# A change to a kernel

A Trainium2 kernel in raw Bass. Each change is traced through the code before it is run; then its result is given, and at the end why.

## The inputs

From the reference program:

~~~python
D_MODEL = 1024
BATCH = 1
SEQ = 256
DEPTH = 2
N_MIXERS = 2
N_A = (DEPTH + 1) // 2
N_B = DEPTH // 2
D_FF = 2816
LRU_WIDTH = D_MODEL
LRU_HEADS = 16
LRU_HEAD_DIM = LRU_WIDTH // LRU_HEADS
LRU_C = 8.0
CONV_WIDTH = 4
SG_WIDTH = D_MODEL
SG_HEADS = 8
SG_HEAD_DIM = SG_WIDTH // SG_HEADS
CHUNK = 128
NORM_EPS = 1e-6
N_META = 16
ATT_HEAD_DIM = 64
ATT_HEADS = D_MODEL // ATT_HEAD_DIM
ATT_KV_HEADS = ATT_HEADS // 8
ATT_WIDTH = ATT_HEADS * ATT_HEAD_DIM
ATT_KV_WIDTH = ATT_KV_HEADS * ATT_HEAD_DIM
WINDOW = 128
ATT_BLOCK = 128
ROT_DIM = ATT_HEAD_DIM // 4
ROPE_THETA = 500000.0
M_HEADS = 4
M_V_DIM = D_MODEL // M_HEADS
M_QK_DIM = M_V_DIM // 2
M_WIDTH = M_HEADS * M_V_DIM
M_QK_WIDTH = M_HEADS * M_QK_DIM
CHUNK_2 = 64
CONV_K = 4
MIX_WIDTH = ATT_WIDTH + M_WIDTH
SPLIT_SIZES = (ATT_WIDTH, ATT_KV_WIDTH, ATT_KV_WIDTH, ATT_WIDTH,
               M_QK_WIDTH, M_QK_WIDTH, M_WIDTH, M_HEADS, M_HEADS, M_WIDTH, M_WIDTH)
IN_WIDTH = sum(SPLIT_SIZES)
EPS = 1e-6
def setup_inputs(seed=0):
    out = dict(first_inputs(seed))
    for name, value in second_inputs(seed + 1).items():
        if name != "x":
            out[name + "_2"] = value
    return out
def setup_inputs(seed=0):
    import zlib
    import numpy as np
    out = dict(_drawn_inputs(seed))
    spreads = {}
    factors = {'rec_gate_a_b': 8.0,
     'rec_gate_x_b': 8.0,
     'sg_v_norm': 3.509,
     'norm_g_2': 8.0,
     'attn_q_norm_g_2': 8.0,
     'attn_k_norm_g_2': 8.0,
     'attn_sink_2': 8.0,
     'mlstm_conv_b_2': 46.096,
     'mlstm_b_i_2': 64.0,
     'mlstm_out_norm_g_2': 8.0}
    for name, (base, spread) in spreads.items():
        noise = np.random.default_rng([zlib.crc32(name.encode()), seed]).standard_normal(out[name].shape)
        drawn = base * np.exp(spread * noise) if base else spread * noise
        out[name] = __import__('jax').numpy.asarray(drawn.astype(out[name].dtype))
    for name, factor in factors.items():
        out[name] = (out[name] * factor).astype(out[name].dtype)
    return out
~~~

## The kernel

This version passes the check below. Parts that the changes do not touch are left out, as marked.

~~~python
import numpy as np
import concourse.bass as bass
from concourse import mybir
from contextlib import ExitStack
P = 128
D = 1024
NC8 = D // P
SEQ = 256
META = 16
L = META + SEQ
FF = 2816
NF = FF // P
DEPTH = 2
KU = 4
CU = 256
RING = 4
LEAD = 3
EPS = 1e-6
NEG = -1e30
BIG = 1e30
# ... lines 21 to 27 stand in the diff
TAIL = 16
FULL = 80
VZ = 5 * DH
NR = 2 * (NC8 + 1)
# ... lines 32 to 38 stand in the diff
    CONST_AT[_n] = _at
    _at += _w
CONST_ALL = _at
def constants():
    c = {n: np.zeros((P, w), np.float32) for n, w in CONST_W.items()}
    i = np.arange(P)
    c["ident"][i, i] = 1
    c["tri"][:] = i[:, None] <= i[None, :]
    def hidden(q, k):
        return ~((k <= q) & ((k < META) | (q - k < P)))
    c["amask"][:, :P] = NEG * hidden(i[:, None], i[None])
    c["amask"][:, P:] = NEG * hidden(P + i[:, None], np.arange(2 * P)[None])
# ... lines 51 to 60 stand in the diff
    for hd in range(ATT_H):
        r = hd % 2 * DH + hd % 8 // 2 * TAIL
        c["tail_head"][r:r + TAIL, hd] = 1
    inv = (500000.0 ** (-np.arange(0, ROT, 2, dtype=np.float32) / ROT)).astype(np.float32)
    ang = np.arange(L, dtype=np.float32)[None] * inv[:, None]
    c["cos"][:] = 1
# ... lines 67 to 80 stand in the diff
        PAR[_n] = (_t, _r, _k)
        _r += _k
EIGHT_TILES = ("rec_out", "sg_out")
PE_ADDS = ("rec_out",)
def plan():
    units, pairs, phases = [], [], {}
    def phase(name, src, layer, rows, cols):
        ub, pb = len(units), len(pairs)
# ... lines 89 to 95 left out
        both = [(p, kn) for p in range(len(cols)) for kn in ks]
        if name in EIGHT_TILES:
            both.sort(key=lambda b: b[1][0])
# ... lines 99 to 127 left out
    _, pb, npairs = PHASES[name]
# ... lines 129 to 189 left out
def build_stack(nc: bass.Bass, consts, x, ffn1_norm, ffn1_w_in, ffn1_w_out, mix_norm, ffn2_norm, ffn2_w_in, ffn2_w_out,
# ... lines 191 to 196 left out
    MUL, ADD, SUB, MAX, MIN = ALU.mult, ALU.add, ALU.subtract, ALU.max, ALU.min
# ... lines 198 to 201 left out
    with ExitStack() as ctx:
        def sb(name, shape, dt=fp32):
            return ctx.enter_context(nc.sbuf_tensor(name, shape, dt))
        def sem(name):
            return ctx.enter_context(nc.semaphore(name))
# ... lines 207 to 218 left out
        par_rows = sb("par_rows", [P, 2, P])
# ... lines 220 to 234 left out
        bank = [ctx.enter_context(nc.psum_tensor(f"bank{i}", [P, 512], fp32)) for i in range(8)]
        ffn_b = pre[:, :, 3:3 + SEQ]
        def cst(name, rows=P):
            return con[0:rows, CONST_AT[name]:CONST_AT[name] + CONST_W[name]]
        ident, tri = cst("ident"), cst("tri")
# ... lines 240 to 245 left out
        def pcol(name, k, rows=P):
            t, r, _ = PAR[name]
            return par[0:rows, t, r + k:r + k + 1]
        at = [0]
        def region(slots, width=L):
            o = at[0]
            at[0] += slots * width
            assert at[0] <= WORK_SLOTS * L, at[0]
            return work[:, o:o + slots * width].rearrange("p (c n) -> p c n", n=width)
# ... lines 255 to 261 left out
        ws_raw, ws_t, bs_all = region(NC8, P), region(NC8, P), region(NC8, P)
        at[0] = mixer_at
        sg_u, sg_v, sg_s = (region(NC8, SEQ) for _ in range(3))
        v_tok = region(2, D)
        sg_r = region(8, 2)
        at[0] = 0
        q = region(NC8)
        qk_at = at[0]
        qk = region(NC8)
        k_att, k_swap, v_att = region(1)[:, 0], region(1)[:, 0], region(1)[:, 0]
        mv = region(NC8)
        mvt = region(3, D)
        prob = region(2, AW)
        score = region(2, MW)
        norm_at = at[0]
        norms = region(4, NT * NR)
        pt = region(2, AW)
        own_at = at[0]
# ... lines 280 to 286 stand in the diff
        qsq = score[:, :, 0:L]
        qc, qs = pt[:, :, 0:L], prob[:, :, 0:L]
        r_t = region(1)[:, 0]
        att_s = region(12, 4)
        g_row = region(6)
# ... lines 292 to 297 stand in the diff
        pt_at = norm_at - MW
        def wide_qk(c, a):
            return work[:, qk_at + c * L + a:qk_at + c * L + a + FULL]
        def wide_pt(at_):
            return work[:, pt_at + at_:pt_at + at_ + FULL]
        n_sq = pt[:, :, 0:L]
        gate_x, gate_t = prob[:, :, 0:L], region(2)
        exp_b, m_b = gate_t[:, 0, :], gate_t[:, 1, :]
        g_x2 = cos_g
        sinks = sb("sinks", [P, DEPTH * ATT_H])
        sink_tail = sb("sink_tail", [P, 2 * DEPTH])
        neg_sinks = sb("neg_sinks", [P, DEPTH * ATT_H])
# ... lines 310 to 312 left out
        meta_t_x = k_att[:, 0:NC8 * META]
        xrow = work[:, 0:3 * D].rearrange("p (t n) -> p t n", n=D)
        orow = work[:, 0:2 * D].rearrange("p (t n) -> p t n", n=D)
        w_loaded = [sem(f"w_loaded{i}") for i in range(RING)]
        hi_made = sem("hi_made")
        lo_made = sem("lo_made")
        unit_done = sem("unit_done")
        first_done = sem("first_done")
        tile_read = sem("tile_read")
        act_hi = sem("act_hi")
        act_ready = sem("act_ready")
        act_new = sem("act_new")
        silu_done, gate_scaled, low_copied, halves_added = (
            sem(n) for n in ("silu_done", "gate_scaled", "low_copied", "halves_added"))
        meta_loaded, meta_t, meta_read, padded = (sem(n) for n in ("meta_loaded", "meta_t", "meta_read", "padded"))
        par_loaded, con_loaded, blk_loaded, sg_loaded, first_par = (
            sem(n) for n in ("par_loaded", "con_loaded", "blk_loaded", "sg_loaded", "first_par"))
        x_loaded = [sem(f"x_loaded{half}") for half in range(2)]
        ones_set, zero_set, cleared = sem("ones_set"), sem("zero_set"), sem("cleared")
        par_t, par_ready, xt_done, xt_read, xt_late, x_squared, h_squared, sq_added = (
            sem(n) for n in ("par_t", "par_ready", "xt_done", "xt_read", "xt_late", "x_squared", "h_squared", "sq_added"))
        sq_done, last_sq, sum_done, rms_done = sem("sq_done"), sem("last_sq"), sem("sum_done"), sem("rms_done")
        pool_ch, dch, ach = sem("pool_ch"), sem("dch"), sem("ach")
        meta_x, meta_hi, fin_sq, fin_sum, final_r, h_final = (
            sem(n) for n in ("meta_x", "meta_hi", "fin_sq", "fin_sum", "final_r", "h_final"))
        decay_e, decay_v = sem("decay_e"), sem("decay_v")
        conv_new, gates_mm, gates_sig, gated_in, ax_new, a2_new, mult2, mult_new = (
            sem(n) for n in ("conv_new", "gates_mm", "gates_sig", "gated_in", "ax_new", "a2_new", "mult2", "mult_new"))
        rec_gelu, rec_bx, scanned, conv_tap0, gate_one = (
            sem(n) for n in ("rec_gelu", "rec_bx", "scanned", "conv_tap0", "gate_one"))
# ... lines 343 to 350 stand in the diff
        kx_mm, kx_read, k_swapped = sem("kx_mm"), sem("kx_read"), sem("k_swapped")
        s_mm, s_max, s_exp, s_rec, s_prob0, s_prob = (
            sem(n) for n in ("s_mm", "s_max", "s_exp", "s_rec", "s_prob0", "s_prob"))
        s_tr, s_pt, s_pv, s_out = sem("s_tr"), sem("s_pt"), sem("s_pv"), sem("s_out")
        g_nx, g_e, g_cm, g_exp = sem("g_nx"), sem("g_e"), sem("g_cm"), sem("g_exp")
        tap0, conv2_new, qk_tanh, qk_new, mt_tr, mt_read = (
            sem(n) for n in ("tap0", "conv2_new", "qk_tanh", "qk_new", "mt_tr", "mt_read"))
        m_qk, m_arg_new, m_exp_new, m_pt_new = (
            sem(n) for n in ("m_qk", "m_arg_new", "m_exp_new", "m_pt_new"))
        m_num, m_sq, m_den, m_ms, ms_read = sem("m_num"), sem("m_sq"), sem("m_den"), sem("m_ms"), sem("ms_read")
        cum_loaded, floor_loaded, rows_stored = sem("cum_loaded"), sem("floor_loaded"), sem("rows_stored")
        gate_rows = nc.dram_tensor("gate_rows", (DEPTH, M_H, 2, L), fp32, kind="Internal").ap()
        m_dsq, m_root, m_sb, m_hm, m_taken = sem("m_dsq"), sem("m_root"), sem("m_sb"), sem("m_hm"), sem("m_taken")
        gate_act, ot_tr, stored = sem("gate_act"), sem("ot_tr"), sem("stored")
        ot_read = [sem(f"ot_read{g}") for g in range(4)]
# ... lines 366 to 388 left out
        def _(sp):
            t, r, k = PAR["ffn1_norm"]
            sp.dma_start(par_rows[r:r + k, t, :], ffn1_norm.rearrange("l (c p) -> (l c) p", p=P)).then_inc(first_par, 16)
            sp.dma_start(con[:, 0:P], consts[:, 0:P]).then_inc(con_loaded, 16)
            rows = dict(ffn1_norm=ffn1_norm, ffn2_norm=ffn2_norm, mix_norm=mix_norm,
# ... lines 394 to 402 left out
            def parameters():
                for n, src in srcs.items():
                    t, r, k = PAR[n]
                    sp.dma_start(par_rows[r:r + k, t, :], src).then_inc(par_loaded, 16)
                for n, src in (("attn_q_norm_g_2", attn_q_norm_g_2), ("attn_k_norm_g_2", attn_k_norm_g_2)):
# ... lines 408 to 413 stand in the diff
                    sp.wait_ge(lo_made, wait)
                sp.dma_start(raw[:, U % RING, 0:n, :], src).then_inc(w_loaded[U % RING], 16)
            small = [(ws_raw[:, :, :], sg_w_s[0].rearrange("h p q -> p h q")),
                     (bs_all[:, :, :], sg_b_s[0].rearrange("(o h) p -> o h p", o=1).broadcast_to((P, NC8, P))),
                     (sinks[:, :], attn_sink_2.rearrange("(o l) h -> o (l h)", o=1).broadcast_to((P, DEPTH * ATT_H)))]
            for g, src in enumerate((mlstm_b_i_2, mlstm_b_f_2)):
                small.append((gbias[:, g * DEPTH:(g + 1) * DEPTH], src.rearrange("l h -> h l")))
            for l in range(DEPTH):
                heads = attn_sink_2[l].rearrange("(g c e) -> g e c", g=2, e=2)
                for g in range(2):
                    for e in range(2):
                        src = heads[g, e].rearrange("(c o) -> c o", o=1).broadcast_to((4, TAIL))
                        dst = sink_tail[e * DH:(e + 1) * DH, 2 * l + g:2 * l + g + 1]
                        for c in range(4):
                            small.append((dst[c * TAIL:(c + 1) * TAIL, :], src[c:c + 1, :].rearrange("c t -> t c")))
            small.append((con[:, P:CONST_ALL], consts[:, P:CONST_ALL]))
            assert 16 * len(small) == SG_LOADS
            def straight(name, first=0):
                ub, pb, npairs = PHASES[name]
                for p in range(first, npairs):
                    for U in units_before(name, p):
                        src, l, k0, n, c0 = UNITS[U]
                        a = dram[src][l]
                        if name == "out01":
                            for dst, s_ in small[2 * (U - ub):2 * (U - ub) + 2]:
                                sp.dma_start(dst, s_).then_inc(sg_loaded, 16)
                        if name.startswith("mif"):
                            sp.wait_ge(lo_made, U - RING + 1)
# ... lines 442 to 448 left out
            def gate_up(name):
# ... lines 450 to 454 left out
                if ub == 0:
                    sp.dma_start(xrow[0:META, 2, :], meta_2).then_inc(meta_loaded, 16)
# ... lines 457 to 461 left out
            sp.wait_ge(zero_set, 1)
# ... lines 463 to 480 left out
            for g, (c0, n, ts) in enumerate(OUT_GROUPS):
                sp.wait_ge(ot_read[g], 1)
                for t in ts:
                    cols = slice(c0 * P, (c0 + n) * P)
                    sp.dma_start(out[0, t * P:(t + 1) * P, cols], orow[:, t, cols]).then_inc(stored, 16)
            sp.wait_ge(stored, 16 * 6)
# ... lines 487 to 494 left out
        def _(pe):
            mm = nc.tensor.matmul
# ... lines 497 to 502 left out
            def unit(U, k0, n, pair, npair_off, xs, N, first, last, ready, off, tiles=2, wide_x=False,
# ... lines 504 to 507 left out
                def bank_free(m):
                    T = 2 * pair + m
                    if T in BANK_OF:
# ... lines 511 to 513 left out
                        if BANK_OF[T] < 4:
                            pe.wait_ge(tile_read, T - 7)
                    elif T in FIRST_BANK and isinstance(off, int) and off == 0:
                        pe.wait_ge(tile_read, T - 7)
                    elif not isinstance(off, int):
                        pe.wait_ge(halves_added, TURNED[T] - 3 + tile_off(off))
                    elif not (T - 3 + off // 2 <= 0):
                        pe.wait_ge(tile_read, T - 3 + tile_off(off))
# ... lines 522 to 556 left out
            def norm_sum(n, T0):
                pe.wait_ge(sq_done, n)
                if n not in ACT_SQUARED:
                    mm(bank[4][:, T0:L], ones[:, :], sumsq[:, T0:L], start=True, stop=True).then_inc(sum_done, 1)
# ... lines 561 to 563 left out
                mm(bank[4][:, T0:L], ones[:, :], rms[:, T0:L], start=False, stop=True).then_inc(sum_done, 1)
# ... lines 565 to 601 left out
            nc.tensor.transpose(bank[0][:, 0:16], par_rows[0:16, 0, :], ident[0:16, 0:16]).then_inc(par_t, 1)
            pe.wait_ge(par_ready, 1)
            for c in range(NC8):
                if c % 4 == 0:
                    pe.wait_ge(x_loaded[c // 4], 32)
                for t in range(2):
                    i_ = nc.tensor.transpose(bank[c][:, t * P:(t + 1) * P], xrow[:, t, c * P:(c + 1) * P], ident)
# ... lines 609 to 611 left out
            def sum_of_x():
                pe.wait_ge(x_squared, 2)
                pe.wait_ge(xt_late, 4)
                for t in range(2):
                    i_ = mm(bank[4][:, META + t * P:META + (t + 1) * P], x_sums[:, t:t + 1].broadcast_to((P, P)), ident,
# ... lines 617 to 623 stand in the diff
                    i_ = nc.tensor.transpose(bank[6][:, c * META:(c + 1) * META], xrow[0:META, 2, c * P:(c + 1) * P],
                                             ident[0:META, 0:META])
                i_.then_inc(meta_t, 1)
                for t in range(2):
                    rows = sum(k for (tt, _, k) in PAR.values() if tt == t)
                    i_ = nc.tensor.transpose(bank[5][:, t * P:t * P + rows], par_rows[0:rows, t, :], ident[0:rows, 0:rows])
# ... lines 630 to 632 left out
            def gate_products(p):
                for c in (2 * p, 2 * p + 1):
# ... lines 635 to 637 left out
                    mm(bank[4 + c % 4][:, 0:SEQ], blocks_a[:, c, :], rec_x[:, c, :], start=True, stop=True)
                    mm(bank[4 + c % 4][:, SEQ:2 * SEQ], blocks_x[:, c, :], rec_x[:, c, :], start=True,
# ... lines 640 to 701 left out
            def rows_of(g, pb):
                c0, n, ts = OUT_GROUPS[g]
                pe.wait_ge(tile_read, 2 * pb + c0 + n)
# ... lines 705 to 709 left out
            k_pad = ((k_up[:, 0, :], k_swap), (k_up[:, 1, :], k_att))
            def v_pad(g, e, t):
                at_ = DH + 2 * DH * g - DH * e
                return va_z[:, t, at_:at_ + P]
            for l in range(DEPTH):
                I0 = len(ITEMS) * l
                def turn(c):
                    n = 9 * l + c
                    if c == 0:
# ... lines 719 to 721 left out
                        for t, (a, b) in enumerate(LT):
                            w = max(b - a, FULL)
                            mm(bank[4][0:w, 3 * NR + t:3 * NR + t + 1], rms_wide[:, a:a + w], ident[:, 0:1], start=True, stop=True)
                    pe.wait_ge(qsq_new, n + 1)
                    for t, (a, b) in enumerate(LT):
                        at = NR * t + 2 * c
# ... lines 728 to 741 stand in the diff
                        mm(bank[7][:, 0:L], cst("k_rows"), r_t, start=True, stop=True)
                        mm(bank[7][:, L:L + NR], cst("tail_rows"), norms[:, 3, 2 * NR:3 * NR], start=True,
                           stop=True).then_inc(rt_mm, 1)
                        return
                    pe.wait_ge(rs_new, l + 1)
                    for t, (a, b) in enumerate(LT):
                        i_ = tr(bank[4][0:NR, P + a:P + b], norms[0:b - a, 3, NR * t:NR * (t + 1)], ident[0:b - a, 0:b - a])
                    i_.then_inc(rt_mm, 1)
                def kx():
                    pe.wait_ge(q_ready, 9 * (l + 1))
                    for t, (a, b) in enumerate(LT):
                        tr(bank[5][0:b - a, t * P:(t + 1) * P], v_att[:, a:b], ident)
                    pe.wait_ge(g_exp, l + 1)
                    for t, (a, b) in enumerate(LT):
                        for w, r in enumerate((3,)):
                            at = 3 * P + 8 * t + 4 * w
                            i_ = tr(bank[5][0:b - a, at:at + 4], g_row[0:4, r, a:b], ident[0:4, 0:4])
                    i_.then_inc(kx_mm, 1)
                def att(v):
# ... lines 761 to 811 left out
                def mvt_chunk(c):
                    n = NC8 * l + c
                    pe.wait_ge(tile_read, 2 * PHASES[f"mv{l}"][1] + c + 1)
# ... lines 815 to 819 left out
                def ml(hd, stage):
# ... lines 821 to 833 left out
                    if stage == 1:
# ... lines 835 to 840 left out
                        for w in range(2):
                            for t, (a, b) in enumerate(LT):
                                at = (2 * hd + w) * P
                                mm(bank[6 + w][:, a:L], mvt[:, t, at:at + P], m_pt[:, MOFF[t]:MOFF[t] + L - a],
                                   start=t == 0, stop=t == 2)
                        for t, (a, b) in enumerate(LT):
                            i_ = mm(bank[4][:, a:L], ones[:, :], m_pt[:, MOFF[t]:MOFF[t] + L - a], start=t == 0, stop=t == 2)
                        i_.then_inc(m_num, 1)
                    if stage == 2:
                        pe.wait_ge(m_sq, n + 1)
# ... lines 851 to 857 stand in the diff
                    if l == 0 and u[0] == 1:
                        pe.wait_ge(fin_sum, 1)
                        mm(bank[5][:, 0:L], ones[:, :], fin_sum_t, start=True, stop=False)
                        pe.wait_ge(fin_sq, NC8)
                        mm(bank[5][:, 0:L], ones[:, :], mv[:, NC8 - 1, :], start=False, stop=False)
                        pe.wait_ge(sq_done, 6)
                        mm(bank[5][:, 0:L], epsc[:, 0:1].broadcast_to((P, P)), sumsq[:, 0:L], start=False,
                           stop=True).then_inc(sum_done, 1)
                        mm(bank[4][:, META:L], ones[:, :], sumsq[:, META:L], start=True, stop=True).then_inc(sum_done, 1)
# ... lines 867 to 869 left out
                    for kind, n in steps[early(steps):]:
                        do[kind](n)
                    u[0] += 1
                def early(steps):
                    return int([k for k, _ in steps[0:2]] == ["att", "att"])
# ... lines 875 to 897 left out
        def _(act):
# ... lines 899 to 934 left out
            def low_half(pr, m, i):
# ... lines 936 to 939 left out
                T = 2 * pr + m
                b = FIRST_BANK.get(T, T % 4) if isinstance(i, int) else T % 4
                nc.scalar.copy(ffn_b[:, m, :], bank[b][:, SEQ:2 * SEQ]).then_inc(low_copied, 1)
            def gate_turn(pb, ub, i, first=None):
# ... lines 944 to 955 left out
                for m in range(2):
                    act.wait_ge(tile_read, 2 * pb + m + 1 + o4)
# ... lines 958 to 962 left out
                for m in range(2):
                    act.wait_ge(tile_read, 2 * pb + 2 + m + 1 + o4)
                    if isinstance(i, int):
                        dst = xview(y_hi, 2 * i + m, SEQ)
                    else:
                        dst = y_hi[:, bass.ds(i * (2 * SEQ) + m * SEQ, SEQ)]
                        act.wait_ge(tile_read, 1)
                    nc.scalar.copy(dst, ffn_h[:, m, :]).then_inc(act_hi, 1)
# ... lines 971 to 975 left out
            def out_phase(name, g, N=SEQ, T0=META, before=None, sq=False, split=None, second=None):
                ub, pb, npairs = PHASES[name]
                for p in range(npairs):
# ... lines 979 to 988 left out
                    if name in PE_ADDS:
                        for m in range(2):
                            T = 2 * (pb + p) + m
# ... lines 992 to 995 left out
                            nc.scalar.copy(h[:, 2 * p + m, META:L], bank[BANK_OF[T]][:, 0:SEQ]).then_inc(tile_read, 1)
                    for m in range(2):
                        c = 2 * p + m
                        act.wait_ge(tile_read, 2 * (pb + p) + m + 1)
# ... lines 1000 to 1010 left out
            for half in range(2):
                cols = slice(half * 4 * P, (half + 1) * 4 * P)
                for t in range(2):
                    act.dma_start(xrow[:, t, cols], x[0, t * P:(t + 1) * P, cols]).then_inc(x_loaded[half], 16)
# ... lines 1015 to 1044 left out
            def taps0(p):
                for c in (2 * p, 2 * p + 1):
                    act.wait_ge(tile_read, 2 * pb + c + 1)
                    activation(rec_x[:, c, :], rec_p[:, c, 0:SEQ], ACT.Identity, scale=pcol("rec_conv_w", c),
                               bias=pcol("rec_conv_b", c)).then_inc(conv_tap0, 1)
# ... lines 1050 to 1077 left out
            def gelu(c, n):
                act.wait_ge(tile_read, 2 * (pb + 4) + c + n)
# ... lines 1080 to 1124 left out
            for p in range(4):
# ... lines 1126 to 1128 left out
                for m in range(2):
                    c = 2 * p + m
                    act.wait_ge(tile_read, 2 * pb + c + 1)
# ... lines 1132 to 1137 left out
            for p in range(4):
# ... lines 1139 to 1146 left out
                for m in range(2):
                    c = 2 * p + m
                    act.wait_ge(tile_read, 2 * pb + c + 1)
                    activation(sg_u[:, c, :], sg_u[:, c, :], ACT.Gelu_apprx_tanh).then_inc(sg_gelu, 1)
            out_phase("sg_out", lambda c: pcol("ffn2_norm", NC8 + c), before=lambda: upper2(range(6, 8)))
            in_phase("in12", 5)
            def final_split(c):
# ... lines 1154 to 1159 left out
                activation(mv[:, c, META:L], h[:, c, META:L], ACT.Square, scale=pcol("final_norm", c)).then_inc(fin_sq, 1)
            out_phase("out12", None, split=final_split)
            for l in range(DEPTH):
                I0 = len(ITEMS) * l
                T0 = META if l == DEPTH - 1 else 0
                def raw_tile(pr, m, dst, N):
                    act.wait_ge(tile_read, 2 * pr + m)
                    if m == 0:
                        act.wait_ge(first_done, FIRSTS[pr] + 1)
# ... lines 1169 to 1174 stand in the diff
                    act.wait_ge(tile_read, 2 * PHASES[f"kv{l}"][1] + 1 if c == 0 else 2 * PHASES[f"aq{l}"][1] + c)
                    if n >= 2:
                        act.wait_ge(turn_mm, n - 1)
                    if c == 0 and l:
                        act.wait_ge(m_hm, M_H * l)
                    activation(qsq[:, n % 2, :], src, ACT.Square).then_inc(qsq_new, 1)
# ... lines 1181 to 1186 left out
                def rt(step):
# ... lines 1188 to 1191 left out
                    act.wait_ge(q_ready, 9 * (l + 1))
# ... lines 1193 to 1198 left out
                def kx():
                    act.wait_ge(k_ready, l + 1)
                    act.wait_ge(padded, l + 2)
                    nc.scalar.copy(k_swap[DH:P, :], k_att[0:DH, :])
                    nc.scalar.copy(k_up[0:DH, 1, :], k_att[DH:P, :]).then_inc(k_swapped, 1)
                def att(v):
                    if 2 <= v <= len(ITEMS) + 1:
# ... lines 1206 to 1210 left out
                        dst = pt[:, v % 2, :]
# ... lines 1212 to 1237 left out
                def silu(c):
# ... lines 1239 to 1241 left out
                    activation(gate_t[:, c % 2, :], qk[:, c, :], ACT.Tanh, scale=0.5).then_inc(qk_tanh, 1)
# ... lines 1243 to 1288 left out
                do = dict(turn=turn, turned=nothing, rt=rt, kx=lambda n: kx(), att=att,
# ... lines 1290 to 1300 left out
                for ph in STREAM:
                    pb = PHASES[f"{ph}{l}"][1]
                    for p in range(PHASES[f"{ph}{l}"][2]):
                        for j, (U, _, _) in enumerate(units_of(pb + p)):
# ... lines 1305 to 1309 left out
                                steps = []
                            if later:
                                gate_chunks(*later)
                                later = None
                            if u == 1:
# ... lines 1315 to 1320 stand in the diff
                                activation(rms[:, 0:L], bank[5][:, 0:L], ACT.Sqrt, scale=1.0 / D,
                                           bias=eps_sq[:, 0:1]).then_inc(rms_done, 1)
                                act.wait_ge(sum_done, 8)
                                activation(sq[:, META:L], bank[4][:, META:L], ACT.Sqrt, scale=1.0 / D,
                                           bias=epsc[:, 0:1]).then_inc(rms_done, 1)
                            if u == 0 and l == 1:
                                root(8, 0)
                            if u == 3:
                                turn(0)
# ... lines 1330 to 1333 left out
                                cum_to_all(l, 0)
                                floor_to_all(l, 0)
                            if u == RS_AT:
                                roots()
                            if j == 1:
                                T = 2 * (pb + p)
# ... lines 1340 to 1345 stand in the diff
                                if ph == "mqk" and p == 0:
                                    act.wait_ge(g_cm, l + 1)
                                    activation(g_row[0:4, 5, :], g_row[0:4, 5, :], ACT.Exp, scale=-2.0).then_inc(g_exp, 1)
                                    act.wait_ge(g_exp, l + 1)
                                    act.dma_start(gate_rows[l], g_row[0:4, 4:6, :]).then_inc(rows_stored, 16)
                                if ph == "mqk":
                                    for m in range(2):
                                        c = 2 * p + m
                                        act.wait_ge(tile_read, T + m + 1)
                                        activation(qk[:, c, :], pre[:, m, 0:L], ACT.Identity,
                                                   scale=pcol("mlstm_conv_w_2", l * 4 * NC8 + c),
                                                   bias=pcol("mlstm_conv_b_2", l * NC8 + c)).then_inc(tap0, 1)
                                if ph == "mo":
                                    for m in range(2):
                                        act.wait_ge(tile_read, T + m + 1)
                                        activation(mv[:, 2 * p + m, T0:L], mv[:, 2 * p + m, T0:L], ACT.Tanh,
                                                   scale=0.5).then_inc(gate_act, 1)
                                if ph in ("ag", "mg"):
                                    for m in range(2):
                                        act.wait_ge(tile_read, T + m + 1)
# ... lines 1366 to 1378 left out
        def _(pool):
# ... lines 1380 to 1382 left out
            TT = nc.gpsimd.tensor_tensor
# ... lines 1384 to 1414 left out
            def h_squares(n, name, T0):
# ... lines 1416 to 1421 left out
                if name in EIGHT_TILES:
                    b = EIGHT_TILES.index(name)
                    for c in range(1, NC8):
# ... lines 1425 to 1428 left out
                        TT(sumsq[:, T0:L], part, squared[c % 2][:, T0:L], ADD).then_inc(
                            sq_added if c < NC8 - 1 else sq_done, 1)
                    return
                squares(lambda c: h[:, c, T0:L], lambda c: pool.wait_ge(tile_read, 2 * pb + c + 1), T0, sq_done,
                        NC8 - (n in ACT_SQUARED), gained_squares if n == 6 else None)
            def gate_scale(f):
                def turn(i):
# ... lines 1436 to 1464 left out
            pool.wait_ge(tile_read, 2 * PHASES["in12"][1])
# ... lines 1466 to 1480 left out
            for l in range(DEPTH):
                I0 = len(ITEMS) * l
                def att(v):
                    if 1 <= v <= len(ITEMS):
# ... lines 1485 to 1488 left out
                        TS = nc.gpsimd.tensor_scalar
                        pool.wait_ge(s_rec, n + 1)
                        if hd is None:
                            TS(pr[:, P:L], pr[:, P:L], rec[:, 0:1], None, MUL).then_inc(s_prob, 1)
                        else:
                            TS(pr[:, P:AW], pr[:, P:AW], rec[:, 1:2], None, MUL).then_inc(s_prob, 1)
                def turn(c):
                    n = 9 * l + c
                    src = k_att if c == 0 else q[:, c - 1, :]
                    pool.wait_ge(tile_read, 2 * PHASES[f"kv{l}"][1] + 1 if c == 0 else 2 * PHASES[f"aq{l}"][1] + c)
                    if c == 0:
                        pool.wait_ge(cos_ready, l + 1)
                        if l:
                            pool.wait_ge(m_hm, M_H * l)
# ... lines 1503 to 1509 stand in the diff
                        pool.wait_ge(rs_new, l + 1)
                        nc.gpsimd.memset(k_up[:, :, :], 0.0).then_inc(padded, 1)
                for u in range(STREAM_UNITS):
                    for kind, n in VISITS[u]:
                        if kind in ("att", "turn"):
                            dict(att=att, turn=turn)[kind](n)
                if l == 0:
                    pool.wait_ge(final_r, 1)
                    for c in range(NC8):
                        link(nc.gpsimd.tensor_scalar(h[:, c, META:L], h[:, c, META:L], pcol("final_norm", c), None, MUL))
# ... lines 1520 to 1523 left out
        def _(dve):
            V = nc.vector
            TT, TS, STT = V.tensor_tensor, V.tensor_scalar, V.scalar_tensor_tensor
# ... lines 1527 to 1562 left out
            def scaled(pr, m, dst, N, T0, off=0):
                wait_tile(pr, m, off)
                TT(dst, tile(pr, m, N), rstd[:, T0:L], MUL).then_inc(tile_read, 1)
            def gate_turn(pb, ub, i, f, count, first=None):
# ... lines 1567 to 1576 left out
                for m in range(2):
                    dve.wait_ge(low_copied, 44 * f + m + 1 + 4 * i)
                    TT(ffn_t[:, m, :], tile(pb, m, SEQ), ffn_b[:, m, :], ADD).then_inc(halves_added, 1)
                if halves:
                    inverse(first, META)
                for m in range(2):
                    dve.wait_ge(halves_added, 44 * f + m + 1 + 4 * i)
                    TT(ffn_t[:, m, :], ffn_t[:, m, :], rstd[:, META:L], MUL).then_inc(tile_read, 1)
                for U in range(ub + early, ub + 4):
                    split_w(U + LEAD, o)
                for m in range(2):
                    dve.wait_ge(low_copied, 44 * f + m + 3 + 4 * i)
                    T = 2 * (pb + 1) + m
                    up = bank[FIRST_BANK.get(T, T % 4) if isinstance(i, int) else T % 4]
                    TT(ffn_h[:, m, :], up[:, 0:SEQ], ffn_b[:, m, :], ADD).then_inc(halves_added, 1)
                for m in range(2):
                    dve.wait_ge(halves_added, 44 * f + m + 3 + 4 * i)
                    dve.wait_ge(gate_scaled, 22 * f + m + 1 + 2 * i)
                    TT(ffn_h[:, m, :], ffn_h[:, m, :], ffn_r[:, m, :], MUL).then_inc(tile_read, 1)
# ... lines 1596 to 1609 left out
            def out_phase(name, g, count, half=0.5, N=SEQ, T0=META, before=None, split=None, second=None):
                ub, pb, npairs = PHASES[name]
                for p in range(npairs):
# ... lines 1613 to 1619 left out
                    if name in EIGHT_TILES:
                        for m in range(2) if name not in PE_ADDS else ():
                            c = 2 * p + m
                            wait_tile(pb + p, m)
                            STT(out=h[:, c, T0:L], in0=tile(pb + p, m, N), scalar=half, in1=h[:, c, T0:L], op0=MUL,
                                op1=ADD).then_inc(tile_read, 1)
                        for m in range(2):
                            c = 2 * p + m
                            dve.wait_ge(tile_read, 2 * (pb + p) + m + 1)
                            split_x(x_lo, x_hi, c, N, h[:, c, T0:L], count + c, g(c))
                        continue
                    for m in range(2):
# ... lines 1632 to 1636 left out
                        STT(out=h[:, c, T0:L], in0=tile(pb + p, m, N), scalar=half, in1=h[:, c, T0:L], op0=MUL,
                            op1=ADD).then_inc(tile_read, 1)
# ... lines 1639 to 1686 left out
            def decays_of_lambda(unit):
# ... lines 1688 to 1693 left out
                if unit == 13:
# ... lines 1695 to 1700 left out
                    TS(decay[:, 3, :], decay[:, 9, :], 4.0, None, MUL).then_inc(decay_v, 1)
# ... lines 1702 to 1725 left out
            def scans(cs):
# ... lines 1727 to 1730 left out
                for c in cs:
                    dve.wait_ge(rec_bx, c + 1)
                    V.tensor_tensor_scan(rec_g[:, c, :], rec_a[:, c, :], rec_x[:, c, :], 0.0, MUL, ADD).then_inc(scanned, 1)
# ... lines 1734 to 1742 left out
            for p in range(8):
                for j, (U, _, _) in enumerate(units_of(pb + p)):
# ... lines 1745 to 1752 left out
                    if r in (2, 4):
                        dve.wait_ge(tile_read, 2 * pb + r)
# ... lines 1755 to 1764 left out
                    if j == 1:
# ... lines 1766 to 1768 left out
                        if p in (2, 3):
                            dve.wait_ge(tile_read, 2 * (pb + p) + 2)
# ... lines 1771 to 1799 left out
            for g in range(4):
                t, c0 = g // 2, 4 * (g % 2)
                dve.wait_ge(vt_tr, g + 1)
                TS(v_tok[:, t, c0 * P:(c0 + 4) * P], bank[5 + g % 3][:, :], sg_r[:, 1, t:t + 1], None, MUL).then_inc(vt_read, 1)
# ... lines 1804 to 1853 left out
            def rsqrt(y, x, t):
                i32 = mybir.dt.int32
                link(TS(y.bitcast(i32), x.bitcast(i32), 1, None, ALU.logical_shift_right))
                link(TS(y.bitcast(i32), y.bitcast(i32), -1, 0x5F3759DF, MUL, ADD))
                for _ in range(3):
                    link(TT(t, y, y, MUL))
                    link(STT(out=t, in0=t, scalar=-0.5, in1=x, op0=MUL, op1=MUL))
                    link(STT(out=y, in0=t, scalar=1.5, in1=y, op0=ADD, op1=MUL))
            for l in range(DEPTH):
                I0 = len(ITEMS) * l
                narrow = l == DEPTH - 1
                T0 = META if narrow else 0
                def tables():
                    gq, gk = pcol("attn_q_norm_g_2", l), pcol("attn_k_norm_g_2", l)
                    sc = DH ** -0.5
                    if l:
# ... lines 1870 to 1877 stand in the diff
                    if l:
                        dve.wait_ge(m_hm, M_H * l)
                    TT(g_row[0:4, 3, :], b0[0:4, 0:L], rstd[0:4, :], MUL)
                    link(TT(g_row[0:4, 0, :], b0[32:36, 0:L], rstd[32:36, :], MUL))
                    TS(g_row[0:4, 3, :], g_row[0:4, 3, :], gbias[:, l:l + 1], None, ADD)
                    link(TS(g_row[0:4, 0, :], g_row[0:4, 0, :], gbias[:, DEPTH + l:DEPTH + l + 1], None, ADD))
                    V.tensor_copy(g_row[0:1, 4, 0:1], g_row[0:1, 0, 0:1]).then_inc(tile_read, 2)
                    STT(out=g_row[0:4, 1, :], in0=g_row[0:4, 0, :], scalar=-1.0, in1=g_row[0:4, 0, :], op0=MUL,
                        op1=MIN).then_inc(g_nx, 1)
                def forget_rows(part):
# ... lines 1888 to 1894 left out
                    link(V.tensor_tensor_scan(g_row[0:4, 2, :], g_row[0:4, 0, :], g_row[0:4, 1, :], 0.0, MUL, ADD))
                    link(TT(g_row[0:4, 3, :], g_row[0:4, 3, :], g_row[0:4, 2, :], SUB))
                    link(V.tensor_tensor_scan(g_row[0:4, 4, :], g_row[0:4, 3, :], g_row[0:4, 3, :], 0.0, MAX, MAX))
                    link(TT(g_row[0:4, 5, :], g_row[0:4, 2, :], g_row[0:4, 4, :], ADD))
                    TS(g_row[0:4, 5, :], g_row[0:4, 5, :], M_MIN, None, MAX).then_inc(g_cm, 1)
                def rs():
                    dve.wait_ge(roots_new, l + 1)
                    link(V.reciprocal(norms[:, 3, :], norms[:, 0, :]))
                    TS(norms[:, 2, :], norms[:, 3, :], -1.0, None, MUL).then_inc(rs_new, 1)
                def token_eps():
                    at = 3 * NR
                    dve.wait_ge(turn_mm, 9 * (l + 1))
                    TS(eps_t[:, 0:2], bank[4][:, at:at + 2], EPS, None, MUL)
                    link(TS(eps_t[0:TAIL, 2:3], bank[4][0:TAIL, at + 2:at + 3], EPS, None, MUL))
                    TT(eps_t[:, 0:2], eps_t[:, 0:2], bank[4][:, at:at + 2], MUL)
                    TT(eps_t[0:TAIL, 2:3], eps_t[0:TAIL, 2:3], bank[4][0:TAIL, at + 2:at + 3], MUL).then_inc(eps_new, 1)
# ... lines 1911 to 1918 stand in the diff
                    link(TT(tail_t, bank[7][:, L + 2:L + NR], cst("tail_head"), MUL))
                    link(V.tensor_reduce(tail_r[:, 0:2], tail_t.rearrange("p (g n) -> p g n", g=2), mybir.AxisListType.X, ADD))
                    TS(tail_r[:, 2:4], tail_r[:, 0:2], -1.0, None, MUL)
                def kx():
                    dve.wait_ge(kx_mm, l + 1)
                    dve.wait_ge(padded, l + 2)
                    V.tensor_copy(k_up[0:DH, 0, :], k_att[0:DH, :])
                    for t, (a, b) in enumerate(LT):
                        i_ = V.tensor_copy(va_z[0:b - a, t, DH:VZ].rearrange("p (g n) -> p g n", n=P)[:, :, 0:DH],
                                           bank[5][0:b - a, t * P:(t + 1) * P].rearrange("p (g n) -> p g n", n=DH))
                    dve.wait_ge(k_swapped, l + 1)
                    link(i_)
                    V.memset(k_att[0:DH, :], 0.0)
                    V.tensor_copy(g_tok[:, 0:2, :], bank[5][:, 3 * P:3 * P + 16].rearrange("p (t n) -> p t n", n=8)[:, :, 0:4])
                    V.tensor_copy(g_tok[0:TAIL, 2, :], bank[5][0:TAIL, 3 * P + 16:3 * P + 20]).then_inc(kx_read, 1)
                def att(v):
                    if v < len(ITEMS):
# ... lines 1936 to 1942 left out
                        if hd is None:
                            link(V.tensor_tensor_reduce(s[:, 0:L], bank[4][:, 0:L], cst("tmask"), 1.0, NEG, ADD, MAX, mx[:, 0:1]))
                            TS(nm[:, 0:1], mx[:, 0:1], tail_r[:, 2 + g:3 + g], neg_tail[:, 2 * l + g:2 * l + g + 1], MUL, MIN).then_inc(s_max, 1)
# ... lines 1946 to 1955 left out
                    if v >= 3:
                        g, hd = ITEMS[v - 3]
                        n = I0 + v - 3
                        if hd is None:
                            dve.wait_ge(s_pv, n + 1)
                            V.tensor_copy(q[:, 4 * g:4 * g + 4, 2 * P:L],
                                          bank[7][:, 0:DH].rearrange("p (c t) -> p c t", t=TAIL)).then_inc(s_out, 1)
# ... lines 1963 to 1965 left out
                def silued(c):
                    dve.wait_ge(qk_tanh, NC8 * l + c + 1)
                    STT(out=qk[:, c, :], in0=gate_t[:, c % 2, :], scalar=1.0, in1=qk[:, c, :], op0=ADD, op1=MUL).then_inc(qk_new, 1)
                def att_later(v):
                    if v < len(ITEMS):
# ... lines 1971 to 1976 left out
                        TS(pr, pr, att_s[:, 8 + i, 0:1], None, MUL).then_inc(s_prob0, 1)
# ... lines 1978 to 2010 left out
                def ml_later(hd, stage):
# ... lines 2012 to 2027 left out
                    if stage == 2:
                        dve.wait_ge(m_ms, n + 1)
                        dve.wait_ge(m_den, n + 1)
                        STT(out=d_max, in0=d_max, scalar=256 * EPS, in1=bank[5][:, 0:L], op0=MUL, op1=ADD).then_inc(ms_read, 1)
# ... lines 2032 to 2084 left out
                do = dict(turn=nothing, turned=turn, rt=lambda n: rt() if n else None, kx=lambda n: kx(), att=att,
                          silu=nothing, silued=silued, mvt=nothing, ml=lambda hs: ml(*hs))
                do_later = dict(att=att_later, ml=lambda hs: ml_later(*hs))
                def tiles(ph, p, pr):
                    if ph == "kv":
                        dve.wait_ge(tile_read, 2 * pr + 1)
# ... lines 2091 to 2096 left out
                    if ph == "mqk":
                        dve.wait_ge(tile_read, 2 * pr)
# ... lines 2099 to 2218 left out
~~~

## The check

Each version is built for the chip and then run in the instruction-level simulator with its race detector on. The run must end, and the outputs must be finite and agree with the reference within bounds. A version can fail by a data race, a semaphore race, a deadlock, NaN or inf, wrong values, a read of memory that it has not written, or a refusal by the build. The simulator fills memory that was never written with NaN and refuses most reads of bytes that still belong to an earlier tile.

## Change 1, to the kernel above

~~~diff
--- before.py
+++ after.py
@@ -21,7 +21,7 @@
 ATT_H, DH, M_H, QK_D = 16, 64, 4, 128
 ROT = 16
 M_MIN = -41.0
-WORK_SLOTS = 65
+WORK_SLOTS = 67
 AW = 3 * P
 LT = [(0, 128), (128, 256), (256, 272)]
 NT = len(LT)
@@ -32,7 +32,7 @@
 MOFF = [0, L, L + (L - 128)]
 MW = MOFF[2] + 16
 C_AQ, C_KV, C_AG, C_MQK, C_MV, C_MIF, C_MO, C_MG = 0, 1024, 1280, 2304, 3328, 4352, 4360, 5384
-CONST_W = dict(ident=P, tri=P, amask=AW, tmask=L, mmask=P, rot=P, head_mean=2, cos=L, sin=L, k_rows=P, tail_rows=P, tail_head=ATT_H)
+CONST_W = dict(ident=P, tri=P, amask=AW, tmask=L, mmask=P, head_mean=2, cos=L, sin=L, k_rows=P, tail_rows=P, tail_head=ATT_H)
 CONST_AT = {}
 _at = 0
 for _n, _w in CONST_W.items():
@@ -51,10 +51,6 @@
     c["tmask"][:] = NEG * hidden(2 * P + i[:, None] % TAIL, np.arange(L)[None])
     c["mmask"][:] = BIG * (i[None] < i[:, None])
     half = ROT // 2
-    for h0 in (0, DH):
-        for d in range(half):
-            c["rot"][h0 + half + d, h0 + d] = -1
-            c["rot"][h0 + d, h0 + half + d] = 1
     c["head_mean"][i, i // DH] = 1.0 / DH
     c["k_rows"][i // DH, i] = 1
     c["tail_rows"][i % TAIL, i] = 1
@@ -67,14 +63,14 @@
     for h0 in (0, DH):
         for k in (0, half):
             c["cos"][h0 + k:h0 + k + half] = np.cos(ang)
-            c["sin"][h0 + k:h0 + k + half] = np.sin(ang)
+            c["sin"][h0 + k:h0 + k + half] = np.sin(ang) * (1 if k else -1)
     return np.concatenate([c[n] for n in CONST_W], 1)
 PAR = {}
 for _t, _rows in enumerate([
     [("ffn1_norm", 16), ("ffn2_norm", 16), ("mix_norm", 16), ("final_norm", 8), ("rec_conv_w", 32), ("rec_conv_b", 8),
      ("rec_gate_a_b", 8), ("rec_gate_x_b", 8), ("rec_lambda", 8), ("sg_v_norm", 8)],
     [("norm_g_2", 16), ("mlstm_conv_w_2", 64), ("mlstm_conv_b_2", 16), ("mlstm_out_norm_g_2", 16),
-     ("attn_q_norm_g_2", 2), ("attn_k_norm_g_2", 2)],
+     ("attn_q_norm_g_2", 2), ("attn_k_norm_g_2", 2), ("attn_q_crossed", 2), ("attn_k_crossed", 2)],
 ]):
     _r = 0
     for _n, _k in _rows:
@@ -280,7 +276,7 @@
         va_z = region(3, VZ)
         q_tail = region(2, P)
         cos_g = region(2)
-        rot_g = region(2, P)
+        sin_g = region(2)
         tail_r = region(1, 4)[:, 0]
         tail_t = region(1, ATT_H)[:, 0]
         eps_t = region(1, 4)[:, 0]
@@ -292,6 +288,7 @@
         g_tok = region(3, 4)
         s_b = work[:, own_at:own_at + L]
         cum_row, floor_row = g_row[:, 0, :], g_row[:, 1, :]
+        crossed_k, crossed_q = qk[:, NC8 - 1, :], mv
         d_max, d_root = (work[:, own_at + k * L:own_at + (k + 1) * L] for k in (1, 2))
         k_up = cos_g
         m_arg, m_pt = score[:, 0, :], score[:, 1, :]
@@ -343,8 +340,8 @@
         sg_gelu, sg_sqs, sg_sum, sg_rms = sem("sg_gelu"), sem("sg_sqs"), sem("sg_sum"), sem("sg_rms")
         ws_tr, ws_read, vt_tr, vt_read, sg_mm, sg_read = (
             sem(n) for n in ("ws_tr", "ws_read", "vt_tr", "vt_read", "sg_mm", "sg_read"))
-        cos_ready, qsq_new, qc_new, turn_mm, rot_mm, q_ready = (
-            sem(n) for n in ("cos_ready", "qsq_new", "qc_new", "turn_mm", "rot_mm", "q_ready"))
+        cos_ready, qsq_new, qc_new, turn_mm, crossed, q_ready = (
+            sem(n) for n in ("cos_ready", "qsq_new", "qc_new", "turn_mm", "crossed", "q_ready"))
         rs_new, rt_mm, rt_read, k_ready, tail_new = (
             sem(n) for n in ("rs_new", "rt_mm", "rt_read", "k_ready", "tail_new"))
         eps_new, roots_new = sem("eps_new"), sem("roots_new")
@@ -408,6 +405,13 @@
                     t, r, k = PAR[n]
                     for e in range(2):
                         sp.dma_start(par_rows[r:r + k, t, e * DH:(e + 1) * DH], src).then_inc(par_loaded, 16)
+                half = ROT // 2
+                for n, src in (("attn_q_crossed", attn_q_norm_g_2), ("attn_k_crossed", attn_k_norm_g_2)):
+                    t, r, k = PAR[n]
+                    both = par_rows[r:r + k, t, :].rearrange("l (e d) -> l e d", e=2)
+                    for a, b, w in ((0, half, half), (half, 0, half), (ROT, ROT, DH - ROT)):
+                        g = src[:, b:b + w].rearrange("l (o d) -> l o d", o=1).broadcast_to((k, 2, w))
+                        sp.dma_start(both[:, :, a:a + w], g).then_inc(par_loaded, 16)
             def load(U, src, wait):
                 n = UNITS[U][3]
                 if wait is not None:
@@ -617,7 +621,7 @@
                             start=True, stop=True)
                 i_.then_inc(sum_done, 1)
             def parameters():
-                pe.wait_ge(par_loaded, 16 * 17)
+                pe.wait_ge(par_loaded, 16 * 23)
                 pe.wait_ge(xt_late, 4)
                 pe.wait_ge(meta_loaded, 16)
                 for c in range(NC8):
@@ -728,14 +732,6 @@
                         w = max(b - a, FULL)
                         i_ = mm(bank[4][0:w, at:at + 2], score[:, n % 2, a:a + w], cst("head_mean"), start=True, stop=True)
                     i_.then_inc(turn_mm, 1)
-                def turned(c):
-                    n = 9 * l + c
-                    pe.wait_ge(qc_new, n + 1)
-                    pe.wait_ge(cos_ready, l + 1)
-                    if c >= 2:
-                        pe.wait_ge(q_ready, n - 1)
-                    mm(bank[5 + n % 2][:, 0:L], rot_g[:, 0 if c else 1, :], qs[:, n % 2, :], start=True,
-                       stop=True).then_inc(rot_mm, 1)
                 def rt(step):
                     if step:
                         pe.wait_ge(rt_read, l + 1)
@@ -851,7 +847,7 @@
                         for w in range(2):
                             i_ = mm(bank[5][:, 0:L], ones[:, :], n_sq[:, w, :], start=w == 0, stop=w == 1)
                         i_.then_inc(m_ms, 1)
-                do = dict(turn=turn, turned=turned, rt=rt, kx=lambda n: kx(), att=att,
+                do = dict(turn=turn, turned=lambda n: None, rt=rt, kx=lambda n: kx(), att=att,
                           silu=lambda n: None, silued=lambda n: None, mvt=mvt_chunk, ml=lambda hs: ml(*hs))
                 u = [0]
                 def visits(j):
@@ -1169,6 +1165,12 @@
                     else:
                         act.wait_ge(unit_done, units_of(pr)[-1][0] + 1)
                     nc.scalar.copy(dst, bank[(2 * pr + m) % 4][:, 0:N]).then_inc(tile_read, 1)
+                def cross(src, dst, landed):
+                    half = ROT // 2
+                    act.wait_ge(tile_read, landed)
+                    for a in (0, DH):
+                        for x, y in ((a, a + half), (a + half, a)):
+                            act.dma_start(dst[x:x + half], src[y:y + half]).then_inc(crossed, 16)
                 def turn(c):
                     n = 9 * l + c
                     src = k_att if c == 0 else q[:, c - 1, :]
@@ -1315,6 +1317,7 @@
                                 if l:
                                     act.wait_ge(m_hm, M_H * l)
                                 raw_tile(pb, 0, k_att, L)
+                                cross(k_att, crossed_k, 2 * pb + 1)
                             if u == 1 and l == 0:
                                 root_table()
                                 act.wait_ge(sum_done, 7)
@@ -1340,6 +1343,7 @@
                                 if ph == "aq":
                                     for m in range(2):
                                         raw_tile(pb + p, m, q[:, 2 * p + m, T0:L], L - T0)
+                                    cross(q[:, 2 * p:2 * p + 2, T0:L], crossed_q[:, 2 * p:2 * p + 2, T0:L], T + 2)
                                 if ph == "mif":
                                     act.wait_ge(g_nx, l + 1)
                                     activation(g_row[0:4, 2, :], g_row[0:4, 1, :], ACT.Exp).then_inc(g_e, 1)
@@ -1503,7 +1507,8 @@
                         nc.gpsimd.memset(va_z[:, :, :], 0.0)
                     if n >= 2:
                         pool.wait_ge(q_ready, n - 1)
-                    TT(qs[:, n % 2, :], src, cst("sin"), MUL)
+                    pool.wait_ge(crossed, 64 * (5 * l + (2 + (c - 1) // 2 if c else 1)))
+                    TT(qs[:, n % 2, :], crossed_q[:, c - 1, :] if c else crossed_k, sin_g[:, 0 if c else 1, :], MUL)
                     TT(qc[:, n % 2, :], src, cos_g[:, 0 if c else 1, :], MUL).then_inc(qc_new, 1)
                     if c == NC8:
                         pool.wait_ge(qc_new, n + 1)
@@ -1870,8 +1875,8 @@
                         dve.wait_ge(m_hm, M_H * l)
                     TS(cos_g[:, 0, :], cst("cos"), gq, sc, MUL, MUL)
                     TS(cos_g[:, 1, :], cst("cos"), gk, None, MUL)
-                    TS(rot_g[:, 0, :], cst("rot"), gq, sc, MUL, MUL)
-                    TS(rot_g[:, 1, :], cst("rot"), gk, None, MUL).then_inc(cos_ready, 1)
+                    TS(sin_g[:, 0, :], cst("sin"), pcol("attn_q_crossed", l), sc, MUL, MUL)
+                    TS(sin_g[:, 1, :], cst("sin"), pcol("attn_k_crossed", l), None, MUL).then_inc(cos_ready, 1)
                 def gates_in(pr):
                     wait_tile(pr, 1)
                     b0 = bank[(2 * pr) % 4]
@@ -1911,8 +1916,8 @@
                 def turn(c):
                     n = 9 * l + c
                     dst = k_att if c == 0 else q[:, c - 1, :]
-                    dve.wait_ge(rot_mm, n + 1)
-                    TT(dst, bank[5 + n % 2][:, 0:L], qc[:, n % 2, :], ADD).then_inc(q_ready, 1)
+                    dve.wait_ge(qc_new, n + 1)
+                    TT(dst, qs[:, n % 2, :], qc[:, n % 2, :], ADD).then_inc(q_ready, 1)
                 def rt():
                     dve.wait_ge(rt_mm, 2 * l + 2)
                     TT(k_att, k_att, bank[7][:, 0:L], MUL).then_inc(k_ready, 1)
~~~

### Trace

1. The hunks, in order.
 - `WORK_SLOTS` goes from 65 to 67, and `CONST_W` loses `rot`.
 - `constants()` drops the rot fill, and `sin` gains a minus sign on the first half of each group.
 - `PAR` tile 1 gains `attn_q_crossed` and `attn_k_crossed`, two rows each.
 - `rot_g` (2 x 128 columns) becomes `sin_g` (2 x 272 columns).
 - `crossed_k` names `qk[:, 7, :]` and `crossed_q` names `mv`.
 - Semaphore `rot_mm` becomes `crossed`.
 - SP gets six more DMAs on `par_loaded`, and PE's wait goes from 17 to 23 times 16.
 - PE's `turned` goes, with its waits on `qc_new`, `cos_ready` and `q_ready`, its matmul and its use of banks 5 and 6.
 - ACT gets `cross`, called once for k and once per `aq` pair.
 - Pool's `turn` waits on `crossed` and reads the crossed rows with `sin_g`.
 - DVE's `tables` makes `sin_g`, and its `turn` waits on `qc_new` and adds `qs` and `qc`.

2. Space. The work tensor grows by 2*272*4 = 2176 bytes per partition, and the constants shrink by 512. The net is 1664 bytes. The region itself grows by 544 - 256 = 288 columns, and the change adds two slots of 272. The full total cannot be formed from the printed lines.

3. Parameter rows. Old tile 1 held 16+64+16+16+2+2 = 116 rows. The new one holds 120, within 128, and PE's transpose takes `rows` from `PAR`. The copy into `par` is left out. The old count of 17 is 13 entries (16 names less `ffn1_norm` and the two attention norms) plus 2*2. The new loop adds 2*3 = 6, giving 23. The segments (0,8,8), (8,0,8) and (16,16,48) cover columns 0..63 of both halves. The wait is for the full total, so the shared semaphore `par_loaded` is sound here.

4. Arithmetic. The removed matrix gave out[d] = -g[d+8]·x[d+8]·sin and out[d+8] = g[d]·x[d]·sin. The new row d holds x[d+8], sin is negative there, and the crossed gain is g[d+8]. Row d+8 holds x[d] with a positive sin and g[d]. The values match, and the scale `sc` is kept on the q table only.

5. Do the rows that `cross` never writes matter? It writes partitions 0..15 and 64..79, while Pool reads all 128. There `sin_g` is zero, so any finite old content gives zero. At layer 0, `mv[:, c, META:L]` is written by `ACT.Square` on all partitions. The slot `qk[:, 7, :]` rests on earlier mixer regions in `work`, whose layout is left out. At layer 1 `mv` and this slot hold layer 0's finite tiles, including columns 0..15 that the narrow cross skips. A never-written byte would hold NaN here, but no printed line shows one.

6. Are old readers of `mv` finished when the first q cross lands at layer 0? At u == 1 PE waits `fin_sum` and `fin_sq` 8, reads `mv[:, NC8 - 1, :]`, then increments `sum_done`. ACT does `act.wait_ge(sum_done, 7)` in the same unit, before any `aq` pair. Matmuls complete in program order, so this closes. At layer 1, `act.wait_ge(m_hm, M_H * l)` stands before k's raw tile and its cross.

7. DMA source and legality. `cross` waits `tile_read` at `2 * pb + 1` for k and at `T + 2` for a q pair. That covers the copies on ACT, whose increments are attached to the copies themselves. Source and destination are SBUF slices of eight partitions taken through dim 0, without cast or transpose, issued from ACT. Pool's operands are all SBUF.

8. DVE's `turn` waits `qc_new` n+1. Pool writes `qs` first and `qc` second, and the increment is on the second. Each core handles the same partitions for both, and the removed PE line used the same signal to read `qs`. The ring of two is guarded by `pool.wait_ge(q_ready, n - 1)`. The wait on `cos_ready` stays in Pool's `turn(0)`, so removing PE's copy of it loses nothing.

9. Counts on `crossed`. Each cross issues 4 DMAs of 16, so 64. A layer has 1 + 4 crosses, so 320. Pool's thresholds at layer 0 are 64 for c=0, 128 for c=1 and 2, 192 for c=3 and 4, 256 for c=5 and 6, and 320 for c=7 and 8. Layer 1 starts at 384 and ends at 640. Each threshold can be reached, so no deadlock follows from the totals.

10. Can a threshold be reached by other increments than those of its own cross? All ten crosses share the one `crossed`. ACT issues k's four DMAs at u == 1. The printed code has no wait on `crossed` on ACT, so the question is whether ACT is otherwise held until k has landed. ACT's next steps towards the first `aq` cross include `raw_tile`, with waits on `tile_read`, `first_done` and `unit_done`, and `turn`, which waits `turn_mm` from n >= 2. `turn_mm` comes from PE after `qsq_new`, which ACT itself makes; it does not pass through `crossed`. PE's `turned`, which tied PE to Pool through `qc_new`, is removed by this change.

11. The remaining chain would be Pool's `qc_new`, then DVE's `turn`, then DVE's later weight splits, then PE. ACT's `turn(0)` is at u == 3, while `kv` precedes `aq` in the waits that use its `tile_read`. With two units a pair and `mif` between `kv` and `aq`, the first cross of q falls at u == 5. Weights are split `LEAD = 3` units ahead, so a DVE stall at `turned(0)` would not hold back that unit. The exact `STREAM` and `VISITS` are left out, but no printed wait orders k's landing before the first q cross is issued.

12. Consequence, with numbers. Let three of k's DMAs land and the fourth stand at 10, making 58. The first q cross adds 6 or more at once, and `crossed` reads 64. Pool passes `wait_ge(crossed, 64)` with part of `crossed_k` stale. The same holds for 128 against the second q cross, and so on. The Trainium skill's DMA page says exactly this: two DMAs in flight on one semaphore let a wait pass early. It also says completion is not FIFO per issuing engine and that HWDGE posts 16 - k immediately. Issuing all crosses from ACT's queue therefore does not repair the order. The passing code's `x_loaded` is one semaphore per half, and `par_loaded` is waited at its total.

13. Later overwrites. `qk[:, 7]` is rewritten by the last `mqk` pair and `mv` by the `mv` phase. ACT's `rt` waits `q_ready` 9*(l+1), which follows Pool's last read. Its place in the visits is left out, so this is only a lesser doubt.

14. Weighing. The arithmetic, the counts and the parameter loads hold. The partial thresholds on `crossed`, with several crosses in flight, are met by increments of different DMAs, and nothing printed orders them. The stale read of `crossed_k` or `crossed_q` is its consequence. Uninitialised rows and slot reuse rank below it. The forecast is a semaphore race at Pool's wait on `crossed`.

Verdict before the run: it fails with a semaphore race (chance of passing: 17 in 100).

### Result

The version failed with a semaphore race.

~~~text
SemaphoreRace: Activation (I-10273) increments semaphore 180:crossed from 64 to 80 and is not ordered after Pool (I-11970)'s wait for it >= 64, which can be met by Activation (I-10238) (incremented it to 16), Activation (I-10239) (incremented it to 32), Activation (I-10240) (incremented it to 48), Activation (I-10241) (incremented it to 64) and also by Activation (I-10239) (incremented it to 32), Activation (I-10240) (incremented it to 48), Activation (I-10241) (incremented it to 64) and this update: on hardware the wait may pass after either.
~~~

## Trying a fix

Steps 10 and 12 found this. I-10238 to I-10241 are k's four DMAs, whose 64 on `crossed` Pool's I-11970 awaits; I-10273, likely the first q cross, can stand in for I-10238. Each cross must therefore be issued only after all earlier ones have landed.

~~~diff
--- before.py
+++ after.py
@@ -1166,7 +1166,9 @@
                         act.wait_ge(unit_done, units_of(pr)[-1][0] + 1)
                     nc.scalar.copy(dst, bank[(2 * pr + m) % 4][:, 0:N]).then_inc(tile_read, 1)
-                def cross(src, dst, landed):
+                def cross(src, dst, landed, before):
                     half = ROT // 2
                     act.wait_ge(tile_read, landed)
+                    if before:
+                        act.wait_ge(crossed, 64 * before)
                     for a in (0, DH):
                         for x, y in ((a, a + half), (a + half, a)):
@@ -1318,5 +1320,5 @@
                                     act.wait_ge(m_hm, M_H * l)
                                 raw_tile(pb, 0, k_att, L)
-                                cross(k_att, crossed_k, 2 * pb + 1)
+                                cross(k_att, crossed_k, 2 * pb + 1, 5 * l)
                             if u == 1 and l == 0:
                                 root_table()
@@ -1344,5 +1346,6 @@
                                     for m in range(2):
                                         raw_tile(pb + p, m, q[:, 2 * p + m, T0:L], L - T0)
-                                    cross(q[:, 2 * p:2 * p + 2, T0:L], crossed_q[:, 2 * p:2 * p + 2, T0:L], T + 2)
+                                    cross(q[:, 2 * p:2 * p + 2, T0:L], crossed_q[:, 2 * p:2 * p + 2, T0:L], T + 2,
+                                          5 * l + 1 + p)
                                 if ph == "mif":
                                     act.wait_ge(g_nx, l + 1)
~~~

ACT waits for 64 per earlier cross, 64 to 576 over the two layers, so each later increment is ordered after those that Pool's threshold counts. The awaited DMAs are already issued and need no other engine, so no deadlock follows, and no semaphore or space is added. What remains is a fault the race hid: unwritten bytes in the rows of `mv` or `qk` that no cross fills, or a later overwrite of these slots before Pool has read them. Chance of passing: 77 in 100.

The patched version passed the check.

The pass confirms that the race is gone and that no second fault showed in the check; the patched version was not run on a chip. The patch cures the fault with an order that partial counts on one shared semaphore can rest on: crosses no longer overlap, and ACT holds its later work until the earlier crosses have landed. So "Each cross must therefore be issued only after all earlier ones have landed" is too strong: separate semaphores for the crosses in flight would also do.

## Why change 1 failed

A wait for a partial total is safe against a later increment that is ordered after the wait or after the increments that it counts. The Trainium skill's DMA page gives the ground: copies in flight on one semaphore can fill each other's count. Before the change no crossing DMA existed: PE's matmul raised `rot_mm` by one, in program order. On a chip Pool could read rows of `crossed_k` not yet landed; that was not run.

The trace in hindsight. The forecast was right, and steps 10 to 12 decided it. Recounted: 4 copies of 16 make 64 a cross, five crosses 320 a layer, 640 in all; 13 + 4 = 17 parameter loads and 6 more make 23; the work tensor adds 2176 bytes and the constants shrink by 512, net 1664.

Step 11's order of `kv` before `aq` and its placing of the first q cross rested on left-out lines (`STREAM`, `VISITS`); the message bears out only that another increment on `crossed` is unordered. The patched version keeps the row layout of step 5 and the reuse of step 13, and the check objected to neither.

To carry over. When several batches of DMAs share one semaphore and a consumer waits for a partial total, check that the next batch is issued only after that wait or after the copies that it counts have landed; otherwise its early increments can stand in for a copy that has not landed.
